# A change to a kernel

A Trainium2 kernel in raw Bass. Each change is traced through the code before it is run; then its result is given, and at the end why.

## The inputs

From the reference program:

~~~python
D_MODEL = 1024
BATCH = 1
SEQ = 256
DEPTH = 2
D_MIX = D_MODEL
RET_HEADS = 4
RET_HEAD_DIM = 128
RET_WIDTH = RET_HEADS * RET_HEAD_DIM
RET_CHUNK = 128
GDN_HEADS = 4
GDN_HEAD_DIM = 128
GDN_WIDTH = GDN_HEADS * GDN_HEAD_DIM
GDN_CHUNK = 64
CONV_K = 5
D_FF = 2816
MEM_LEN = 256
XATTN_HEADS = 4
XATTN_HEAD_DIM = D_MODEL // XATTN_HEADS
ROPE_BASE = 10000.0
NORM_EPS = 1e-6
N_SUBLAYERS = 4
IN_COLS = 4 * RET_WIDTH + 4 * GDN_WIDTH + 4 * GDN_HEADS
IN_SPLITS = (RET_WIDTH, 2 * RET_WIDTH, 3 * RET_WIDTH, 4 * RET_WIDTH,
             4 * RET_WIDTH + 3 * GDN_WIDTH, 4 * RET_WIDTH + 4 * GDN_WIDTH,
             4 * RET_WIDTH + 4 * GDN_WIDTH + 2 * GDN_HEADS)
DEPTH_2 = 1
SSM_EXPAND = 2
SSM_D_INNER = SSM_EXPAND * D_MODEL
SSM_HEAD_DIM = 64
SSM_N_HEADS = SSM_D_INNER // SSM_HEAD_DIM
SSM_N_GROUPS = 4
SSM_D_STATE = 128
SSM_CONV = 4
SSM_CHUNK = 128
SSM_CONV_DIM = SSM_D_INNER + 2 * SSM_N_GROUPS * SSM_D_STATE
ATT_HEAD_DIM = 128
ATT_HEADS_PER_GROUP = 4
def setup_inputs(seed=0):
    out = dict(first_inputs(seed))
    for name, value in second_inputs(seed + 1).items():
        if name != "x":
            out[name + "_2"] = value
    return out
def setup_inputs(seed=0):
    import zlib
    import numpy as np
    out = dict(_drawn_inputs(seed))
    spreads = {}
    factors = {'gdn_norm': 3.676,
     'norm_mix_2': 3.123,
     'b_gate_2': 22.393,
     'conv_b_2': 8.0,
     'd_skip_2': 30.528,
     'ssm_norm_2': 5.119,
     'norm_ffn_2': 3.335}
    for name, (base, spread) in spreads.items():
        noise = np.random.default_rng([zlib.crc32(name.encode()), seed]).standard_normal(out[name].shape)
        drawn = base * np.exp(spread * noise) if base else spread * noise
        out[name] = __import__('jax').numpy.asarray(drawn.astype(out[name].dtype))
    for name, factor in factors.items():
        out[name] = (out[name] * factor).astype(out[name].dtype)
    return out
~~~

## The kernel

This version passes the check below. Parts that the changes do not touch are left out, as marked.

~~~python
from contextlib import ExitStack
import numpy as np
import concourse.bass as bass
from concourse import mybir
F32 = mybir.dt.float32
F32R = mybir.dt.float32r
I32 = mybir.dt.int32
AF = mybir.ActivationFunctionType
ALU = mybir.AluOpType
AX = mybir.AxisListType.X
P = 128
SEQ = 256
NT = SEQ // P
D = 1024
KT = D // P
FF = 2816
CH = FF // 256
# ... lines 18 to 24 left out
FFN_UNITS = 3 * CH
# ... lines 26 to 85 left out
    def count(self, name, k=1):
        self.n[name] = self.n.get(name, 0) + k
        return self.n[name]
# ... lines 89 to 92 left out
def build(nc, a, out):
    ctx = ExitStack()
    with ctx:
        def sb(name, shape, dt=F32):
            return ctx.enter_context(nc.sbuf_tensor(name, shape, dt))
        class Sems(dict):
            def __missing__(self, name):
                self[name] = ctx.enter_context(nc.semaphore(name))
                return self[name]
        sems = Sems()
        whi = [sb(f"whi{i}", [P, UNIT], F32R) for i in range(RING)]
        land0 = nc.sbuf_base
        sb("landing", [P, LAND * UNIT])
        raw = [nc.alloc_sbuf_tensor_at(f"raw{i}", [P, UNIT], F32, offset=land0 + 4 * UNIT * i) for i in range(LAND)]
        wlo = [nc.alloc_sbuf_tensor_at(f"wlo{i}", [P, UNIT], F32R, offset=land0 + 4 * UNIT * i) for i in range(LAND)]
# ... lines 108 to 114 stand in the diff
        sb("h_region", [P, 2048])
        hT = [nc.alloc_sbuf_tensor_at(("hT_hi", "hT_lo")[i], [P, 4, SEQ], F32R, offset=h_base + 4096 * i) for i in range(2)]
        lowerT = nc.alloc_sbuf_tensor_at("lowerT", [P, 16, P], F32, offset=h_base)
        rows = sb("rows", [P, 3, D])
        cst = sb("cst", [P, C_LEN])
        lvl = sb("lvl", [P, 2 * LEVELS * P], mybir.dt.bfloat16)
        msk4 = sb("msk4", [P, 4, P], mybir.dt.bfloat16)
        small = sb("small", [P, 488])
# ... lines 123 to 129 stand in the diff
        LI = cst[:, C_LI:C_LI + P]
        def view(off, *dims):
            n = int(np.prod(dims))
            v = arena[:, off:off + n]
            if len(dims) == 2:
                return v.rearrange("p (a b) -> p a b", a=dims[0])
            if len(dims) == 3:
                return v.rearrange("p (a b c) -> p a b c", a=dims[0], b=dims[1])
# ... lines 138 to 143 stand in the diff
        ub = view(6192, NT, D)
        tmpn = view(8240, NT, D)
        junk = view(10288, D)
        memx = view(11312, NT, D)
        sq = view(0, 8, 256)
        cout = view(3120, 12, 256)
        rqT = view(6192, 4, 256)
        rkT = view(7216, 4, 256)
# ... lines 152 to 155 left out
        kx = view(11312, KT, 256)
# ... lines 157 to 176 left out
        ab = [hT[i][:, 0, 0:P] for i in range(2)]
        abT = view(2560, SEQ)
        qx = view(0, KT, 256)
# ... lines 180 to 210 left out
        mixed = view(4096, KT, 256)
# ... lines 212 to 220 left out
        wdt = [hT[i][:, 0, :] for i in range(2)]
# ... lines 222 to 228 left out
        block = ctx.enter_context(nc.Block())
        @block.sync
        def _(sp):
# ... lines 232 to 241 left out
            for n in range(3, N_UNITS):
                if n >= LAND:
                    sp.wait_ge(sems["unit_done"], n - LAND + 1)
# ... lines 245 to 250 left out
        def _(pool):
# ... lines 252 to 267 left out
            for n in range(N_UNITS):
                pool.wait_ge(sems["w_hi"], p.count("w_hi"))
                for c in range(0, UNIT, UNIT // 4):
                    k = slice(c, c + UNIT // 4)
                    r = pool.tensor_tensor(wlo[n % LAND][:, k], raw[n % LAND][:, k], whi[n % RING][:, k].bitcast(F32),
                                           ALU.subtract)
                r.then_inc(sems["w_lo"], 1)
                if n - 17 in mix0:
                    pool.wait_ge(sems["unit_done"], n - 1)
# ... lines 277 to 283 left out
        def _(act):
            p = Prog(act)
            state = {"split": 0, "row": 0}
            def fn(o, i, f, **k):
                return act.activation(o, i, f, **k)
            def split(k=1):
                for _ in range(k):
                    n = state["split"]
                    if n >= N_UNITS:
                        return
                    s, b = n % RING, n % LAND
                    act.wait_ge(sems[f"raw_landed{b}"], p.count(f"raw_landed{b}", 16))
                    if n >= RING:
                        act.wait_ge(sems["unit_done"], p.value("unit_done", n - RING + 1))
                    fn(whi[s][:], raw[b][:], AF.Copy).then_inc(sems["w_hi"], 1)
                    state["split"] += 1
            def split_to(u):
                split(max(0, min(u + RING, N_UNITS) - state["split"]))
# ... lines 302 to 324 left out
            def post_root(t, half, last):
                def rows_ready(h):
                    if 2 * t + h < 3:
                        act.wait_ge(sems["rows_done"], p.count("rows_done"))
                    else:
                        act.wait_ge(sems["unit_done"], last + 1)
# ... lines 331 to 342 left out
            def u_hi(t):
                for h in range(2):
                    b = 4 + 2 * t + h
                    act.wait_ge(sems[f"act_bank{b}"], p.count(f"act_bank{b}"))
                    fn(uT[0][:, 4 * h:4 * h + 4, t * P:(t + 1) * P], bank[b][:, :].rearrange("p (a b) -> p a b", a=4), AF.Copy)\
                        .then_inc(sems["u_hi"], 1)
            def boundary(half, last):
# ... lines 350 to 356 left out
                split()
                u_hi(1)
                split()
            def hi_parts(dst, banks):
                for n, b in enumerate(banks):
                    act.wait_ge(sems[f"act_bank{b}"], p.count(f"act_bank{b}"))
                    fn(dst[0][:, 2 * n:2 * n + 2, :], bank[b][:, :].rearrange("p (a b) -> p a b", a=2), AF.Copy)\
                        .then_inc(sems["hi_part"], 1)
            def ffn(u0, memory=False, late=None):
                for c in range(CH):
# ... lines 367 to 387 stand in the diff
                        row()
                    if c == CH - 3 and late:
                        late()
                return u0 + 32
            row()
            act.wait_ge(sems["eps_set"], p.count("eps_set"))
            root_table()
            def rotary_tables():
                act.wait_ge(sems["angle"], p.count("angle"))
# ... lines 397 to 401 left out
                fn(cosT[:, :], cosT[:, :], AF.Copy, scale=-2.0, bias=1.0).then_inc(sems["trig"], 1)
# ... lines 403 to 407 left out
            def memory_hi(t, b0):
                for h in range(2):
                    b = b0 + h
                    act.wait_ge(sems[f"act_bank{b}"], p.count(f"act_bank{b}"))
                    fn(mT[0][:, 4 * h:4 * h + 4, t * P:(t + 1) * P], bank[b][:, :].rearrange("p (a b) -> p a b", a=4), AF.Copy)\
                        .then_inc(sems["mem_hi"], 1)
            for L in range(DEPTH):
                base = L * LAYER_UNITS
                if L == 0:
                    first_root(0)
                    split()
                    u_hi(0)
                    first_root(1)
                    split()
                    u_hi(1)
                    split(2)
# ... lines 424 to 426 left out
                act.dma_start(memx, a["mem"]).then_inc(sems["mem_in"], 16)
# ... lines 428 to 436 left out
                def tok_out(j, b):
                    u = m0 + (j if j < 2 else j + 10)
                    act.wait_ge(sems["unit_done"], u + 1)
                    bv = bank[b][:, :].rearrange("p (a b) -> p a b", a=2)
                    if j < 2:
                        fn(rv[:, :, j * 256:(j + 1) * 256], bv, AF.Copy).then_inc(sems["tok_out"], 1)
                    else:
                        fn(osb[:, :, (j - 2) * 256:(j - 1) * 256], bv, AF.Silu).then_inc(sems["tok_out"], 1)
                    split_to(u + 1)
                act.wait_ge(sems["small_in"], p.count("small_in", 16))
                fn(ab[0], small[:, S_AB:S_AB + P], AF.Copy).then_inc(sems["ab_hi"], 1)
# ... lines 448 to 452 left out
                def conv_out(g):
                    act.wait_ge(sems["conv"], p.count("conv", 2))
                    r = fn(cout[:, 4 * g:4 * g + 4, :], cout[:, 4 * g:4 * g + 4, :], AF.Silu)
# ... lines 456 to 460 left out
                for j in range(6):
                    act.wait_ge(sems["unit_done"], m0 + 2 + j + 1)
# ... lines 463 to 486 left out
                def swap(j):
                    u = m0 + 8 + j
                    act.wait_ge(sems["unit_done"], p.value("unit_done", u + 1))
# ... lines 490 to 492 left out
                    fn(sw[j % 2][0:64], bv[64:128], AF.Copy)
                    fn(sw[j % 2][64:128], bv[0:64], AF.Copy).then_inc(sems["swapped"], 1)
# ... lines 495 to 515 left out
                def memory_out(n):
                    u = m0 + 16 + n
                    b = memory_bank[n]
                    act.wait_ge(sems["unit_done"], p.value("unit_done", u + 1))
                    fn(kx[:, 2 * n:2 * n + 2, :] if n < 4 else vx[n - 4],
                       bank[b][:, :].rearrange("p (a b) -> p a b", a=2), AF.Copy)\
# ... lines 522 to 525 left out
                for l in range(FIRST_LEVEL, LAST_LEVEL + 1):
                    for h in range(HEADS):
                        b = product_bank[h]
                        act.wait_ge(sems[f"act_bank{b}"], p.count(f"act_bank{b}"))
                        fn(DT[h], bank[b][:, :].rearrange("p (a b) -> p a b", a=4), AF.Copy)\
# ... lines 531 to 537 left out
                for j in range(4):
                    b = product_bank[j]
                    act.wait_ge(sems[f"act_bank{b}"], p.count(f"act_bank{b}"))
                    fn((ktok if j < 2 else vtok)[:, j % 2, :], bank[b][:, :], AF.Copy).then_inc(sems[f"act_read{b}"], 1)
# ... lines 542 to 548 left out
                for h in range(HEADS):
                    b = step_bank(1, h)
                    act.wait_ge(sems[f"act_bank{b}"], p.count(f"act_bank{b}"))
                    fn(LM[h][:, 0:2, :], bank[b][:, 0:256].rearrange("p (a b) -> p a b", a=2), AF.Copy)\
# ... lines 553 to 572 left out
                def query_out(h):
                    u = m0 + 28 + h
                    act.wait_ge(sems["unit_done"], p.value("unit_done", u + 1))
                    fn(qx[:, 2 * h:2 * h + 2, :], bank[h][:, :].rearrange("p (a b) -> p a b", a=2), AF.Copy)\
# ... lines 577 to 579 left out
                def exponentials_x(h):
                    act.wait_ge(sems["xmax"], p.count("xmax"))
                    nm = st[:, 12 + 2 * h:14 + 2 * h]
                    fn(nm, nm, AF.Copy, scale=-1.0 / 16)
# ... lines 584 to 593 left out
                def probs_out_x(h):
                    b = (0, 1, 4, 5)[h]
                    act.wait_ge(sems[f"act_bank{b}"], p.count(f"act_bank{b}"))
                    fn(pxT[h % 2], bank[b][:, :].rearrange("p (a b) -> p a b", a=2), AF.Copy)\
                        .then_inc(sems[f"act_read{b}"], 1)
                def head_hi_x(h):
                    act.wait_ge(sems[f"act_bank{4 + h}"], p.count(f"act_bank{4 + h}"))
                    fn(uT[0][:, 2 * h:2 * h + 2, :], bank[4 + h][:, :].rearrange("p (a b) -> p a b", a=2), AF.Copy)\
                        .then_inc(sems["hi_part"], 1)
                split_to(m0 + 28)
                for h in range(2):
                    act.wait_ge(sems["unit_done"], m0 + 28 + h + 1)
                    fn(qtok[h], bank[h][:, :].rearrange("p (a b) -> p a b", a=2), AF.Copy).then_inc(sems["q_tok"], 1)
                split_to(m0 + 30)
                for h in range(2):
                    act.wait_ge(sems[f"act_bank{h}"], p.count(f"act_bank{h}"))
                    fn(qx[:, 2 * h:2 * h + 2, :], bank[h][:, :].rearrange("p (a b) -> p a b", a=2), AF.Copy)\
# ... lines 611 to 648 left out
            fn(wdt[0], small[:, Z_WD:Z_WD + 256], AF.Copy).then_inc(sems["wdt_hi"], 1)
            def conv_in(g, j):
                u = b2 + 5 * g + j + (0 if g else 2)
                act.wait_ge(sems["unit_done"], p.value("unit_done", u + 1))
# ... lines 653 to 658 left out
            def conv_silu(g, part):
                act.wait_ge(sems["conv"], p.count("conv", 1 if part else 2))
                v = cout2[g % 2][:, 4:6, :] if part else cout2[g % 2][:, 0:4, :]
                fn(v, v, AF.Silu).then_inc(sems["conv_silu"], 1)
            def z_out(g, j):
                u = b2 + 5 * g + (3 + j if g else j)
                act.wait_ge(sems["unit_done"], u + 1)
                fn(zg[:, :, j * 256:(j + 1) * 256], half2((z_bank if g else first_z_bank)[j]), AF.Silu)\
# ... lines 667 to 682 left out
            for g in range(SSM_GROUPS):
# ... lines 684 to 691 left out
                for c in range(2):
                    b = (1, 7)[c]
                    act.wait_ge(sems[f"act_bank{b}"], p.count(f"act_bank{b}"))
                    fn(xs[:, c, :], bank[b][:, :], AF.Copy).then_inc(sems["xs_out"], 1)
                if g < SSM_GROUPS - 1:
                    conv_in(g + 1, 0)
                else:
                    act.wait_ge(sems["unit_done"], p.value("unit_done", att0 + 1))
                    split_to(att0 + 1)
                act.wait_ge(sems["act_bank0"], p.count("act_bank0"))
                fn(Ssb, bank[0][:, :], AF.Copy).then_inc(sems["act_read0"], 1)
                for hp in range(4):
                    if hp == 2 and g < SSM_GROUPS - 1:
                        conv_in(g + 1, 1)
                    elif hp == 2:
                        act.wait_ge(sems["unit_done"], p.value("unit_done", att0 + 2))
# ... lines 708 to 713 left out
                else:
                    act.wait_ge(sems["unit_done"], p.value("unit_done", att0 + 3))
# ... lines 716 to 720 left out
            def swap(pr, j):
                u = att0 + 9 * pr + j
                act.wait_ge(sems["unit_done"], p.value("unit_done", u + 1))
# ... lines 724 to 726 left out
                fn(sw2[j % 2][0:64], bv[64:128], AF.Copy)
                fn(sw2[j % 2][64:128], bv[0:64], AF.Copy).then_inc(sems["swapped"], 1)
                split_to(u + 1)
            def value_out(pr, g):
                u = att0 + 9 * pr + 6 + g
                act.wait_ge(sems["unit_done"], p.value("unit_done", u + 1))
                fn(va[:, g], half2((6, 7, 6)[g]), AF.Copy).then_inc(sems["tok_out"], 1)
                split_to(u + 1)
            def gate_out(j):
                u = att0 + 18 + j
                act.wait_ge(sems["unit_done"], p.value("unit_done", u + 1))
# ... lines 738 to 750 left out
            def probs_out():
                for g in range(3):
                    b = (6, 7, 0)[g]
                    act.wait_ge(sems[f"act_bank{b}"], p.count(f"act_bank{b}"))
                    fn(PTb[:, g], half2(b), AF.Copy).then_inc(sems["probs_T"], 1)
            def head_out(pr, hh):
                act.wait_ge(sems["act_bank3"], p.count("act_bank3"))
                fn(hT[0][:, 2 * pr + hh, :], bank[3][:, 0:SEQ], AF.Copy).then_inc(sems["hi_part"], 1)
# ... lines 759 to 792 left out
            for n in range(4):
                act.wait_ge(sems["mixed"], p.count("mixed"))
                fn(uT[0][:, 2 * n:2 * n + 2, :], mixed[:, 2 * n:2 * n + 2, :], AF.Copy).then_inc(sems["hi_part"], 1)
# ... lines 796 to 803 left out
        def _(dve):
# ... lines 805 to 812 left out
            def pre_scale(t, w):
# ... lines 814 to 817 left out
                for h in range(2):
                    c = slice(h * 512, (h + 1) * 512)
                    stt(ub[:, t, c], x[:, t, c], r, w[:, c], ALU.mult, ALU.mult).then_inc(sems["u_ready"], 1)
            def u_lo(t, h):
                b = 4 + 2 * t + h
                dve.wait_ge(sems["u_hi"], p.count("u_hi"))
                o = (slice(None), slice(4 * h, 4 * h + 4), slice(t * P, (t + 1) * P))
                tt(uT[1][o], bank[b][:, :].rearrange("p (a b) -> p a b", a=4), uT[0][o].bitcast(F32), ALU.subtract)\
# ... lines 826 to 836 left out
            def post_add(t, h):
                c = slice(h * 512, (h + 1) * 512)
                stt(x[:, t, c], bank[2 * t + h][:, :], st[:, 46 + t:47 + t], x[:, t, c], ALU.mult, ALU.add)\
                    .then_inc(sems[f"x_part{2 * t + h}"], 1)
            def row_add(t, h, last):
                c = slice(h * 512, (h + 1) * 512)
                if 2 * t + h < 3:
                    dve.wait_ge(sems["rows_done"], p.count("rows_done"))
                else:
                    dve.wait_ge(sems["unit_done"], last + 1)
                tt(x[:, t, c], bank[2 * t + h][:, :], x[:, t, c], ALU.add).then_inc(sems[f"x_part{2 * t + h}"], 1)
# ... lines 848 to 862 left out
                u_lo(1, 1)
                p.skip("rows_done", 3)
            def lo_parts(dst, banks):
                for n, b in enumerate(banks):
                    dve.wait_ge(sems["hi_part"], p.count("hi_part"))
                    k = slice(2 * n, 2 * n + 2)
                    tt(dst[1][:, k, :], bank[b][:, :].rearrange("p (a b) -> p a b", a=2), dst[0][:, k, :].bitcast(F32),
                       ALU.subtract).then_inc(sems[f"dve_read{b}"], 1)
            def ffn(u0, memory=False, tables=None):
# ... lines 872 to 888 stand in the diff
                        tables()
            dve.memset(st[:, 60:61], EPS)
            dve.memset(st[:, 61:62], 4 * EPS)
            dve.memset(st[:, 0:60], 0.0).then_inc(sems["eps_set"], 1)
            def rotary_angles():
                dve.wait_ge(sems["cst_in"], p.count("cst_in", 16))
                dve.wait_ge(sems["pos_in"], p.count("pos_in", 16))
                dve.tensor_copy(turns, posi)
                dve.drain()
                ts(angle, turns, cst[:, C_INV:C_INV + 1], None, ALU.mult)
                dve.drain()
                ts(turns, angle, float(1.0 / TWO_PI), 12582912.0, ALU.mult, ALU.add)
                dve.drain()
                ts(turns, turns, 12582912.0, None, ALU.subtract)
# ... lines 903 to 906 left out
                for c in (c1, c2, c3):
                    stt(angle, turns, -c, angle, ALU.mult, ALU.add)
# ... lines 909 to 922 left out
            def memory_lo(t, b0):
                for h in range(2):
                    o = (slice(None), slice(4 * h, 4 * h + 4), slice(t * P, (t + 1) * P))
                    dve.wait_ge(sems["mem_hi"], p.count("mem_hi"))
                    tt(mT[1][o], bank[b0 + h][:, :].rearrange("p (a b) -> p a b", a=4), mT[0][o].bitcast(F32), ALU.subtract)\
                        .then_inc(sems[f"dve_read{b0 + h}"], 1)
            for L in range(DEPTH):
# ... lines 930 to 949 left out
                tt(ab[1], small[:, S_AB:S_AB + P], ab[0].bitcast(F32), ALU.subtract).then_inc(sems["ab_lo"], 1)
                rel = cst[:, C_REL:C_REL + 512].rearrange("p (a b) -> p a b", a=2)
                for h in range(HEADS):
# ... lines 953 to 955 left out
                    tt(dret[h], dret[h], sw[h % 2], ALU.subtract).then_inc(sems["ret_arg"], 1)
                    dve.drain()
                def convolve(j):
                    dve.wait_ge(sems["center_tap"], p.count("center_tap"))
                    for k in (0, 1, 3, 4):
                        n0, n1 = max(0, 2 - k), min(SEQ, SEQ + 2 - k)
                        for i in range(2):
                            o = cout[:, 2 * j + i, n0:n1]
                            r = stt(o, bank[2 + j][:, i * SEQ + n0 + k - 2:i * SEQ + n1 + k - 2], cv[:, 2 * j + i, k:k + 1], o,
                                    ALU.mult, ALU.add)
# ... lines 966 to 968 left out
                def rotate(j):
# ... lines 970 to 975 left out
                    tt(dst, bv, sw[j % 2], ALU.add).then_inc(sems["rotated"], 1)
# ... lines 977 to 984 left out
                def decay_arg(h):
                    b = (3, 4, 7, 7)[h]
                    dve.wait_ge(sems[f"dve_bank{b}"], p.count(f"dve_bank{b}"))
                    for i in range(4):
                        c, dr = i % 2, i // 2
                        r = ts(DT[h][:, i, :], bank[b][:, i * P:(i + 1) * P], gat[:, c, 24 + 4 * dr + h:25 + 4 * dr + h],
                               0.0, ALU.subtract, ALU.min)
# ... lines 992 to 1008 left out
                def ret_center(t):
# ... lines 1010 to 1012 left out
                    dve.tensor_reduce(m, ot, AX, ALU.add)
                    dve.drain()
                    stt(ot, m[:, :, None].to_broadcast((P, 4, P)), -1.0 / P, ot, ALU.mult, ALU.add)\
# ... lines 1016 to 1025 left out
                tt(gat[:, :, 0:8], abk[:, :, 0:8], dtb, ALU.add)
# ... lines 1027 to 1032 left out
                for j in range(4):
                    dve.wait_ge(sems["l2_scale"], p.count("l2_scale"))
                    k = slice(2 * j, 2 * j + 2)
# ... lines 1036 to 1038 left out
                tt(gat[:, :, 0:8], gat[:, :, 0:8], gat[:, :, 8:16], ALU.add)
                ts(gat[:, :, 16:24], gat[:, :, 16:24], 1.0, None, ALU.add)
# ... lines 1041 to 1050 left out
                tt(gat[:, :, 40:48], bc[:, :, 8:16], gat[:, :, 24:32], ALU.subtract).then_inc(sems["dve_read2"], 1)
# ... lines 1052 to 1069 left out
                for g in range(4):
                    q = slice(32 * g, 32 * g + 32)
# ... lines 1072 to 1078 left out
                for i, v in enumerate((lanes[:, :, 16:32], flipped[:, 0:16, :], flipped[:, 16:32, :])):
                    dve.drain()
                    stt(lane_sum if i < 2 else lane_lower, v, lane[1 + i], lane_sum, ALU.mult, ALU.add)
                for j in range(BASE - 1):
# ... lines 1083 to 1089 left out
                    tt(o, o, w, ALU.subtract)
# ... lines 1091 to 1095 left out
                for g in range(4):
                    q = slice(32 * g, 32 * g + 32)
                    dve.transpose(inverse[0][q, :, q].rearrange("p i (q x) -> p x i q", q=2), lanes[q])
                dve.drain()
                for h in range(HEADS):
                    k = slice(4 * h, 4 * h + 4)
# ... lines 1102 to 1104 left out
                for l in range(FIRST_LEVEL, LAST_LEVEL + 1):
                    for h in range(HEADS):
                        b = update_bank[h]
                        dve.wait_ge(sems[f"dve_bank{b}"], p.count(f"dve_bank{b}"))
                        for dr in range(2):
                            o = blocks(transposed(h, dr), l, 1 - dr)
                            r = tt(o, o, compact(bank[b], dr, l), ALU.subtract)
# ... lines 1112 to 1172 left out
                for h in range(HEADS):
# ... lines 1174 to 1176 left out
                    tt(ov, ov, DT[h][:, 0:2, :], ALU.add).then_inc(sems["gdn_out"], 1)
# ... lines 1178 to 1199 left out
                def head_lo_x(h):
                    dve.wait_ge(sems["hi_part"], p.count("hi_part"))
                    tt(uT[1][:, 2 * h:2 * h + 2, :], bank[4 + h][:, :].rearrange("p (a b) -> p a b", a=2),
                       uT[0][:, 2 * h:2 * h + 2, :].bitcast(F32), ALU.subtract).then_inc(sems[f"dve_read{4 + h}"], 1)
# ... lines 1204 to 1219 left out
            tt(wdt[1], small[:, Z_WD:Z_WD + 256], wdt[0].bitcast(F32), ALU.subtract).then_inc(sems["wdt_lo"], 1)
# ... lines 1221 to 1242 left out
            for g in range(SSM_GROUPS):
                if g == 0:
# ... lines 1245 to 1254 left out
                    tt(gs[:, :, 128:160], bc[:, :, 32:64], gs[:, :, 64:96], ALU.subtract).then_inc(sems["dve_read1"], 1)
# ... lines 1256 to 1301 left out
                for c in range(2):
                    b = (1, 7)[c]
                    dve.wait_ge(sems[f"dve_bank{b}"], p.count(f"dve_bank{b}"))
                    tt(ytmp[:, c, :], bank[b][:, :], ytmp[:, c, :], ALU.add).then_inc(sems[f"dve_read{b}"], 1)
# ... lines 1306 to 1319 left out
            def rotate(pr, j):
# ... lines 1321 to 1326 left out
                tt((qa, ka)[kind][:, g], rt2[j % 2], sw2[j % 2], ALU.add).then_inc(sems["rotated"], 1)
# ... lines 1328 to 1335 left out
            for pr in range(2):
# ... lines 1337 to 1355 left out
                tt(by_pattern(gat[:, :, 24:30]), by_pattern(gat[:, :, 18:24]), M[:, :, None, :].to_broadcast((P, 2, 3, 2)),
                   ALU.subtract).then_inc(sems["lse_rel"], 1)
# ... lines 1358 to 1388 left out
            for c in range(4):
                dve.wait_ge(sems["unit_done"], p.value("unit_done", b2 + 46 + 2 * c + 2))
# ... lines 1391 to 1394 left out
            for half in range(2):
                dve.wait_ge(sems["unit_done"], p.value("unit_done", b2 + 54 + half + 1))
                for n in (2 * half, 2 * half + 1):
# ... lines 1398 to 1400 left out
                    tt(mixed[:, 2 * n:2 * n + 2, :], mixed[:, 2 * n:2 * n + 2, :], mixt, ALU.add).then_inc(sems["mixed"], 1)
                dve.drain()
                for n in (2 * half, 2 * half + 1):
                    dve.wait_ge(sems["hi_part"], p.count("hi_part"))
                    k = slice(2 * n, 2 * n + 2)
                    tt(uT[1][:, k, :], mixed[:, k, :], uT[0][:, k, :].bitcast(F32), ALU.subtract).then_inc(sems["mixed_lo"], 1)
# ... lines 1407 to 1430 left out
        def _(pe):
            p = Prog(pe)
            state = {"unit": 0, "ffn": 0}
# ... lines 1434 to 1444 left out
            def unit():
                n = state["unit"]
                pe.wait_ge(sems["w_lo"], p.count("w_lo"))
                state["unit"] += 1
                return whi[n % RING], wlo[n % LAND]
            def proj_T(b, reader, src, wait=False, between=None):
                if wait:
                    pe.wait_ge(sems[last_reader[b]], p.count(last_reader[b]))
                    del last_reader[b]
                acquire(b, reader)
                w = unit()
                for j in range(2):
                    for k in range(KT):
                        c = slice(k * 256 + j * P, k * 256 + (j + 1) * P)
                        r = mm3(bank[b][:, j * SEQ:(j + 1) * SEQ], (w[0][:, c], w[1][:, c]),
                                (src[0][:, k, :], src[1][:, k, :]), k == 0, k == KT - 1)
                    if between and j == 0:
                        between()
                r.then_inc(sems["unit_done"], 1)
            def proj_tok(b, reader, src):
                acquire(b, reader)
                w = unit()
                for t in range(NT):
                    for k in range(KT):
                        c = slice(k * 256, (k + 1) * 256)
                        tk = slice(t * P, (t + 1) * P)
                        r = mm3(bank[b][:, t * 256:(t + 1) * 256], (src[0][:, k, tk], src[1][:, k, tk]),
                                (w[0][:, c], w[1][:, c]), k == 0, k == KT - 1)
                r.then_inc(sems["unit_done"], 1)
            def half_rows(w, src, k0, t, h, first=False, last=False):
                for k in range(2):
                    c = slice(k * D + h * 512, k * D + (h + 1) * 512)
                    tk = slice(t * P, (t + 1) * P)
# ... lines 1478 to 1480 left out
            def proj_rows(src, k0, first=False):
                w = unit()
# ... lines 1483 to 1487 left out
                r.then_inc(sems["unit_done"], 1)
            def last_rows(src, k0, ready):
                w = [unit()]
                for t in range(NT):
                    for j in range(2):
                        if t == 0:
                            ready[j]()
                            if j:
                                w.append(unit())
# ... lines 1497 to 1500 left out
                        if t == 1 and j == 0:
                            r.then_inc(sems["unit_done"], 1)
                r.then_inc(sems["unit_done"], 1)
# ... lines 1504 to 1512 left out
            def hi_phase(w, b, t, arriving=False, late=False):
                o = bank[b][:, t * SEQ:(t + 1) * SEQ]
                for k in range(KT):
                    if arriving and k % 4 == 0:
                        pe.wait_ge(sems["u_hi"], p.count("u_hi"))
                    c = slice(k * 256, (k + 1) * 256)
# ... lines 1519 to 1522 left out
            def weights_lo_phase(w, b, t):
                o = bank[b][:, t * SEQ:(t + 1) * SEQ]
                pe.wait_ge(sems["w_lo"], p.count("w_lo"))
                for k in range(KT):
                    r = pe.matmul(o, uT[0][:, k, t * P:(t + 1) * P], w[1][:, k * 256:(k + 1) * 256], start=False, stop=k == KT - 1)
            def lo_phase(w, b, t, arriving=False, late=False):
                o = bank[b][:, t * SEQ:(t + 1) * SEQ]
                for k in range(KT):
# ... lines 1531 to 1534 left out
                    c = slice(k * 256, (k + 1) * 256)
                    r = pe.matmul(o, uT[1][:, k, t * P:(t + 1) * P], w[0][:, c], start=False,
                                  stop=k == KT - 1 and not late)
                return r
            def first_pair(banks, readers):
                a, b = banks
                u_transposes(0)
                if state["unit"] == 0:
                    wa, wb = (whi[0], wlo[0]), (whi[1], wlo[1])
                    state["unit"] = 2
# ... lines 1545 to 1553 left out
                else:
                    wa = unit()
                    acquire(a, readers[0])
                    hi_phase(wa, a, 0, True)
                    wb = unit()
# ... lines 1559 to 1565 left out
                lo_phase(wa, a, 1, True).then_inc(sems["unit_done"], 1)
                lo_phase(wb, b, 1).then_inc(sems["unit_done"], 1)
# ... lines 1568 to 1578 left out
            def split_ready(banks=(4, 5, 6, 7)):
                for b in banks:
                    pe.wait_ge(sems[f"dve_read{b}"], p.count(f"dve_read{b}"))
                    del last_reader[b]
            def memory_transposes(t, b0):
                pe.wait_ge(sems["mem_u"], p.count("mem_u"))
                for h in range(2):
                    last_reader[b0 + h] = f"dve_read{b0 + h}"
                    for k in range(4):
# ... lines 1588 to 1593 stand in the diff
                def h_ready():
                    pe.wait_ge(sems["h_lo"], p.count("h_lo"))
                def first_h():
                    pe.wait_ge(sems["ff_product"], n * CH + 1)
                    for j in range(2):
                        for t in range(NT):
                            r = pe.transpose(bank[0][:, j * SEQ + t * P:j * SEQ + (t + 1) * P],
                                             h0[:, t * SEQ + j * P:t * SEQ + (j + 1) * P], ident)
                    r.then_inc(sems["act_bank0"], 1)
# ... lines 1603 to 1614 stand in the diff
                            for b in (0, 1):
                                last_reader.pop(b, None)
                        proj_rows(hT, 2 - 2 * q, c == 1)
                q = (CH - 1) % 2
                last_rows(hT, (2 - 2 * q, 2 * q), (h_ready, h_ready))
            def part_ready(b):
                pe.wait_ge(sems[f"dve_read{b}"], p.count(f"dve_read{b}"))
                del last_reader[b]
            pe.wait_ge(sems["ident_in"], 16)
            for L in range(DEPTH):
# ... lines 1625 to 1628 left out
                for j in range(2):
                    proj_T(2 + j, "conv", uT)
                pe.wait_ge(sems["ab_lo"], p.count("ab_lo"))
                acquire(0, "dve")
                for k in range(KT):
                    c = slice(k * 16, (k + 1) * 16)
                    r = mm3(bank[0][0:16, 0:SEQ], (ab[0][:, c], ab[1][:, c]), (uT[0][:, k, :], uT[1][:, k, :]),
                            k == 0, k == KT - 1)
                r.then_inc(sems["dve_bank0"], 1)
                for j in range(2, 4):
                    proj_T(2 + j, "conv", uT)
# ... lines 1640 to 1643 left out
                for j in range(4, 6):
                    proj_T(2 + j, "conv", uT)
# ... lines 1646 to 1679 left out
                def key_products(h):
                    b = (5, 2)[h % 2]
                    acquire(b, "dve")
                    for i in range(4):
                        c = i % 2
                        ck = slice(c * P, (c + 1) * P)
# ... lines 1686 to 1688 left out
                proj_T(0, "rotated", uT)
                proj_T(1, "rotated", uT)
# ... lines 1691 to 1700 left out
                proj_T(6, "rotated", uT)
# ... lines 1702 to 1704 left out
                proj_T(7, "rotated", uT)
# ... lines 1706 to 1726 left out
                def memory_half(n):
                    v, half = n // 2, n % 2
                    b = memory_bank[v]
                    if half == 0:
                        acquire(b, "act")
                        unit()
                    n_unit = state["unit"] - 1
                    w = whi[n_unit % RING], wlo[n_unit % LAND]
                    for k in range(KT):
                        if v < 4:
                            c = slice(k * 256 + half * P, k * 256 + (half + 1) * P)
                            r = mm3(bank[b][:, half * SEQ:(half + 1) * SEQ], (w[0][:, c], w[1][:, c]),
                                    (mT[0][:, k, :], mT[1][:, k, :]), k == 0, k == KT - 1)
                        else:
                            c = slice(k * 256, (k + 1) * 256)
                            tk = slice(half * P, (half + 1) * P)
                            r = mm3(bank[b][:, half * 256:(half + 1) * 256], (mT[0][:, k, tk], mT[1][:, k, tk]),
                                    (w[0][:, c], w[1][:, c]), k == 0, k == KT - 1)
                    if half == 1:
                        r.then_inc(sems["unit_done"], 1)
# ... lines 1747 to 1792 left out
                for h in range(HEADS):
                    hc = slice(h * P, (h + 1) * P)
# ... lines 1795 to 1811 left out
                for h in range(HEADS):
# ... lines 1813 to 1816 left out
                    for q in range(2):
                        for dr in range(2):
                            cB = slice((1 - dr) * P, (2 - dr) * P)
# ... lines 1820 to 2047 left out
            for c in range(4):
                for half in range(2):
# ... lines 2050 to 2061 left out
                    r.then_inc(sems["unit_done"], 1)
            for half in range(2):
# ... lines 2064 to 2072 left out
                r.then_inc(sems["unit_done"], 1)
# ... lines 2074 to 2184 left out
~~~

## The check

Each version is built for the chip and then run in the instruction-level simulator with its race detector on. The run must end, and the outputs must be finite and agree with the reference within bounds. A version can fail by a data race, a semaphore race, a deadlock, NaN or inf, wrong values, a read of memory that it has not written, or a refusal by the build. The simulator fills memory that was never written with NaN and refuses most reads of bytes that still belong to an earlier tile.

## Change 1, to the kernel above

~~~diff
--- before.py
+++ after.py
@@ -108,7 +108,8 @@
         x = sb("x", [P, NT, D])
         u_base = nc.sbuf_base
         sb("u_region", [P, 4096])
-        uT = [nc.alloc_sbuf_tensor_at(("uT_hi", "uT_lo")[i], [P, KT, SEQ], F32R, offset=u_base + 8192 * i) for i in range(2)]
+        uT_pair = nc.alloc_sbuf_tensor_at("uT_pair", [P, 2, KT, SEQ], F32R, offset=u_base)
+        uT = [uT_pair[:, i, :, :] for i in range(2)]
         inverse = [nc.alloc_sbuf_tensor_at(f"inverse{i}", [P, 16, P], F32, offset=u_base + 8192 * i) for i in range(2)]
         mT = [sb("memT_hi", [P, KT, SEQ], F32R), sb("memT_lo", [P, KT, SEQ], F32R)]
         h_base = nc.sbuf_base
@@ -123,7 +124,11 @@
         st = sb("st", [P, 64])
         A = 15616
         arena = sb("arena", [P, A])
-        bank = [ctx.enter_context(nc.psum_tensor(f"bank{i}", [P, 512], F32)) for i in range(8)]
+        bank = [ctx.enter_context(nc.psum_tensor(f"bank{i}", [P, 512], F32)) for i in range(4)]
+        gate_up = [ctx.enter_context(nc.psum_tensor(n, [P, 2, 512], F32)) for n in ("gate_banks", "up_banks")]
+        bank += [gate_up[i // 2][:, i % 2, :] for i in range(4)]
+        left = [g[:, :, 0:SEQ] for g in gate_up]
+        right = [g[:, :, SEQ:2 * SEQ] for g in gate_up]
         ident = cst[:, C_IDENT:C_IDENT + P]
         ones = cst[:, C_ONES:C_ONES + P]
         UI = cst[:, C_UI:C_UI + P]
@@ -138,6 +143,8 @@
             return v
         sg = [view(0 + 512 * i, 512) for i in range(2)]
         h0 = view(1024, 512)
+        sg2 = [v.rearrange("p (a b) -> p a b", a=2) for v in sg]
+        gate_r, up_r = view(2048, 2, SEQ), view(2560, 2, SEQ)
         posi = view(13360, 256).bitcast(I32)
         turns, angle = view(13616, 256), view(13872, 256)
         lvl_f32 = view(14128, 2 * LEVELS * P)
@@ -367,21 +374,28 @@
                     q = c % 2
                     g = u0 + (3 * c - 1 if c else 0)
                     act.wait_ge(sems["unit_done"], g + 1)
-                    fn(sg[q], bank[4 + 2 * q if c else 0][:, :], AF.Silu).then_inc(sems["silu_gate"], 1)
+                    if 0 < c < CH - 1:
+                        fn(gate_r, right[0], AF.Copy).then_inc(sems["gate_right"], 1)
+                        split()
+                        act.wait_ge(sems["gate_sum"], p.count("gate_sum"))
+                        fn(sg[q], sg[q], AF.Silu).then_inc(sems["silu_gate"], 1)
+                        act.wait_ge(sems["unit_done"], g + 2)
+                        fn(up_r, right[1], AF.Copy).then_inc(sems["up_right"], 1)
+                    else:
+                        fn(sg[q], bank[4 if c else 0][:, :], AF.Silu).then_inc(sems["silu_gate"], 1)
                     split()
                     if memory and c in (3, 4):
-                        memory_hi(c - 3, (4, 6)[c - 3])
+                        memory_hi(c - 3, 4)
                     if c:
                         act.wait_ge(sems["ff_product"], p.count("ff_product"))
                     else:
                         p.skip("ff_product")
                         act.wait_ge(sems["act_bank0"], p.count("act_bank0"))
-                    h = bank[5 + 2 * q if c else 0][:, :]
-                    fn(hT[0][:, 2 * q:2 * q + 2, :], h.rearrange("p (a b) -> p a b", a=2), AF.Copy)\
-                        .then_inc(sems["h_hi"], 1)
+                    h = left[1] if 0 < c < CH - 1 else bank[5 if c else 0][:, :].rearrange("p (a b) -> p a b", a=2)
+                    fn(hT[0][:, 2 * q:2 * q + 2, :], h, AF.Copy).then_inc(sems["h_hi"], 1)
                     if c == CH - 1:
                         root_table()
-                    split(2 if 0 < c < CH - 1 else 1)
+                    split()
                     if memory and c == 1:
                         memory_roots()
                     if c == 4 and memory:
@@ -872,17 +886,27 @@
                 for c in range(CH):
                     q = c % 2
                     up = u0 + (3 * c if c else 1)
+                    if 0 < c < CH - 1:
+                        dve.wait_ge(sems["gate_right"], p.count("gate_right"))
+                        tt(sg2[q], left[0], gate_r, ALU.add).then_inc(sems["gate_sum"], 1)
+                        dve.wait_ge(sems["up_right"], p.count("up_right"))
+                        tt(left[1], left[1], up_r, ALU.add)
+                        dve.drain()
+                        dve.wait_ge(sems["silu_gate"], p.count("silu_gate"))
+                        h = left[1]
+                        tt(h, sg2[q], h, ALU.mult).then_inc(sems["ff_product"], 1)
+                    else:
+                        dve.wait_ge(sems["silu_gate"], p.count("silu_gate"))
+                        dve.wait_ge(sems["unit_done"], up + 1)
+                        up_b = bank[5 if c else 1][:, :]
+                        tt(up_b if c else h0, sg[q], up_b, ALU.mult).then_inc(sems["ff_product"], 1)
+                        h = (up_b if c else bank[0][:, :]).rearrange("p (a b) -> p a b", a=2)
+                    dve.drain()
                     if memory and c in (3, 4):
-                        memory_lo(c - 3, (4, 6)[c - 3])
-                    dve.wait_ge(sems["silu_gate"], p.count("silu_gate"))
-                    dve.wait_ge(sems["unit_done"], up + 1)
-                    up_b = bank[5 + 2 * q if c else 1][:, :]
-                    tt(up_b if c else h0, sg[q], up_b, ALU.mult).then_inc(sems["ff_product"], 1)
-                    dve.drain()
+                        memory_lo(c - 3, 4)
                     dve.wait_ge(sems["h_hi"], p.count("h_hi"))
-                    h = up_b if c else bank[0][:, :]
-                    tt(hT[1][:, 2 * q:2 * q + 2, :], h.rearrange("p (a b) -> p a b", a=2),
-                       hT[0][:, 2 * q:2 * q + 2, :].bitcast(F32), ALU.subtract).then_inc(sems["h_lo"], 1)
+                    tt(hT[1][:, 2 * q:2 * q + 2, :], h, hT[0][:, 2 * q:2 * q + 2, :].bitcast(F32), ALU.subtract)\
+                        .then_inc(sems["h_lo"], 1)
                     if memory and c == 1:
                         memory_scale()
                     if c == 4 and tables:
@@ -1588,6 +1612,17 @@
                         f = (4 * h + k) * P
                         r = pe.transpose(bank[b0 + h][:, k * P:(k + 1) * P], ub[:, t, f:f + P], ident)
                     r.then_inc(sems[f"act_bank{b0 + h}"], 1)
+            def proj_wide(b, between=None):
+                w = unit()
+                for j in range(2):
+                    o = bank[b + j]
+                    for k in range(KT):
+                        c = slice(k * 256 + j * P, k * 256 + (j + 1) * P)
+                        pe.matmul(o, w[0][:, c], uT_pair[:, :, k, :], start=k == 0, stop=False)
+                        r = pe.matmul(o[:, 0:SEQ], w[1][:, c], uT[0][:, k, :], start=False, stop=k == KT - 1)
+                    if between and j == 0:
+                        between()
+                r.then_inc(sems["unit_done"], 1)
             def ffn(memory=False):
                 n = state["ffn"]
                 state["ffn"] += 1
@@ -1603,12 +1638,22 @@
                 first_pair((0, 1), (None, None))
                 for c in range(1, CH):
                     q = c % 2
-                    mem = memory and c in (3, 4)
-                    proj_T(4 + 2 * q, None, uT, memory and c in (4, 5), first_h if c == 1 else None)
-                    if mem:
-                        pe.wait_ge(sems["h_lo"], n * CH + c)
-                        memory_transposes(c - 3, (4, 6)[c - 3])
-                    proj_T(5 + 2 * q, None, uT, wait=memory and c in (4, 5))
+                    if memory and c in (4, 5):
+                        part_ready(4)
+                        part_ready(5)
+                    elif c > 1:
+                        pe.wait_ge(sems["gate_sum"], p.count("gate_sum"))
+                    if c < CH - 1:
+                        proj_wide(4, first_h if c == 1 else None)
+                        if c > 1:
+                            pe.wait_ge(sems["h_lo"], n * CH + c)
+                        proj_wide(6)
+                    else:
+                        proj_T(4, None, uT)
+                        proj_T(5, None, uT)
+                    if memory and c in (3, 4):
+                        pe.wait_ge(sems["gate_sum"], p.count("gate_sum"))
+                        memory_transposes(c - 3, 4)
                     if c < CH - 1:
                         h_ready()
                         if c == 1:
~~~

### Trace

1. The diff, hunk by hunk.
 - `uT_pair` [P,2,KT,SEQ] at `u_base`; `uT[i]` becomes a view of it.
 - PSUM: `bank[0..3]` single, `gate_banks` and `up_banks` [P,2,512]; `bank[4..7]` become views; `left`/`right` are the 256-column halves.
 - Arena views: `sg2` on `sg`, `gate_r` at 2048..2560, `up_r` at 2560..3072.
 - ACT `ffn`: middle chunks copy the right halves; semaphores `gate_right`, `gate_sum`, `up_right`; memory banks become 4 and 5 for both t; splits move.
 - DVE `ffn`: sums, then product in `left[1]`; `memory_lo` moves behind the product.
 - PE: `proj_wide`; gate in banks 4,5, up in 6,7; waits on `gate_sum`, `h_lo`, `part_ready`.

2. Layout. `uT_pair` is 2·8·256·4 = 16384 bytes, exactly `u_region` (4096 words). Half 1 starts at 8192, where `uT_lo` stood. The halves stay F32R, so `.bitcast(F32)` on slices still yields the same bytes. Each [P,2,512] F32 tensor is 4096 bytes, two whole banks, and `bank[4+i] = gate_up[i // 2][:, i % 2, :]` gives 4,5 to gate and 6,7 to up. The eight banks total 16 KiB, as before.

3. `proj_wide` arithmetic. For j=0, k=0: `pe.matmul(o, w[0][:, c], uT_pair[:, :, k, :], start=k == 0, stop=False)` streams 2·256 = 512 columns into one bank: the limit the Trainium skill gives for a matmul. Left holds w_hi·u_hi, right w_hi·u_lo. Then `w[1]`·`uT[0]` goes to columns 0..255 with start=False. Does the accumulating flag work? The first matmul cleared the bank's bits and set all 512 columns, so the second adds; k=1..7 add to both halves. Left plus right is hi·hi + lo·hi + hi·lo, the three products that the `hi_phase`, `weights_lo_phase` and `lo_phase` functions also form. The right half's last matmul carries stop=False; the Trainium skill (PSUM) says `last_mm` has no observable effect. How the builder views the flat 512-column output against the [2,256] operand is not printed; the element counts agree.

4. Operands of the new instructions. `tt(sg2[q], left[0], gate_r, ...)`, `tt(left[1], left[1], up_r, ...)`, `tt(h, sg2[q], h, ...)` and the `hT[1]` subtraction each take one PSUM tensor input, within the one-PSUM-input rule of the Trainium skill's PSUM page. PSUM writes are fp32. An operand spanning two banks is a free-dimension pattern [2 at step 512, 256].

5. First trip, c=1. PE finishes `first_pair`, whose t=1 `lo_phase` needs the whole of `uT[1]`, hence the `u_lo` reads of banks 4..7. Thus those banks are free despite the dropped `acquire`. `proj_wide(4, first_h)` fills bank 4, runs `first_h` after j=0 as `proj_T` did, then fills 5. `first_h` waits `ff_product` ≥ n·11+1, from chunk 0, whose path does not need chunk 1. The no-wait `proj_wide(6)` follows.

6. Gate handoff at c=2. ACT: `unit_done` g+1, copy `right[0]`, `gate_right`. DVE waits it, reads `left[0]` and `gate_r`, writes `sg2`, `gate_sum`. PE takes `gate_sum` before `proj_wide(4)` of c=3. Could PE overwrite `right[0]` while ACT reads? `gate_sum` follows `gate_right`, so both reads are over. Can ACT refill `gate_r` too early? ACT itself waited on `gate_sum`. The in-place Silu also follows it.

7. Up handoff. ACT waits `g + 2`, copies `right[1]`, `up_right`; DVE adds, `dve.drain()`, waits `silu_gate`, multiplies, `ff_product`. ACT copies `left[1]` to `hT[0]`, `h_hi`; DVE drains and subtracts, `h_lo`. PE's next `proj_wide(6)` waits `h_lo` ≥ n·11+c, which is chunk c−1 finished. `up_r` reuse: ACT writes it after `ff_product` of the previous chunk, whose product sits behind the drain after the add. No bank is touched by two engines at once on these edges.

8. Counts. `gate_sum` rises for c=1..9: 9 per call. PE without memory waits at c=2..10: 9. With memory: top waits at c=2,3 and 6..10 are 7, plus two before `memory_transposes` at c=3,4: 9. At c=3 the values are 2 then 3, at c=4 only 4, at c=6 it is 5. They match the needed chunks. ACT and DVE counts go 9 for 9 as well; `silu_gate`, `ff_product`, `h_lo` still rise 11 times.

9. Memory chunks, as a deadlock question. c=3: PE does gate, up, waits `gate_sum`=3, transposes into 4,5, signals `act_bank4`,`act_bank5`. ACT reaches `memory_hi(0, 4)` after `up_right`. DVE has already issued `ff_product` before `memory_lo`, so neither blocks the other. `memory_lo` increments `dve_read4/5`; PE's `part_ready` takes both at c=4. `mem_u` comes from chunk 1's `memory_scale`. The same loop at c=4 closes at c=5. No cycle.

10. Splits. Middle chunks still make three, ends two. The first moves before the Silu but is still after unit g; the second comes after the up unit instead of after `h_hi`. The units they may wait for, up(c) and down(c−1), need nothing from ACT beyond what precedes them: up(c) needs `h_lo` of c−1, and `gate_sum` needs the copy already issued. The ring depth is left out.

11. Last trip, c=10. `proj_T(4)`, `proj_T(5)` follow `gate_sum` of 9, so 4 and 5 are free; ACT reads bank 4, DVE bank 5. `sg[0]` was last read at c=8, before `gate_sum` of 9. Afterwards `last_rows` waits the last `h_lo`, freeing 4..7. `hT` reuse: chunk c writes follow up(c), later than down(c−2).

12. New arena bytes. `gate_r` and `up_r` cover 2048..3072, clear of `sg`, `h0` (to 1536), `ub` (6192), `memx` (11312) and the angle buffers. `abT` at 2560 belongs to the mixing phase. The placement of `cosT` and some other views is left out, so a live buffer there cannot be excluded; ACT writes both copies before DVE reads them.

13. Weighing. The riskiest new access is the single-buffered rewrite of banks 4..7; `gate_sum` closes the gate pair and the `h_lo` wait on `n * CH + c` closes the up pair. No fault appears in the printed lines. What remains open is an unseen arena tenant and the builder's view of the wide operand. The forecast is a pass.

Verdict before the run: it passes the check (chance of passing: 77 in 100).

### Result

The version passed the check. It also gave the right result on a Trainium2 chip.

## Why change 1 passed

A near version read memory that it had not written, or went out of bounds:

~~~text
RuntimeError: Attempt to read data for sbuf tensor uT_pair_61 (id: 25) accessed memory that's potentially conflicting with
  - uT_hi_59 (line 111, 
~~~

From that version to this one:

~~~diff
--- before.py
+++ after.py
@@ -109,6 +109,6 @@
         u_base = nc.sbuf_base
         sb("u_region", [P, 4096])
-        uT = [nc.alloc_sbuf_tensor_at(("uT_hi", "uT_lo")[i], [P, KT, SEQ], F32R, offset=u_base + 8192 * i) for i in range(2)]
         uT_pair = nc.alloc_sbuf_tensor_at("uT_pair", [P, 2, KT, SEQ], F32R, offset=u_base)
+        uT = [uT_pair[:, i, :, :] for i in range(2)]
         inverse = [nc.alloc_sbuf_tensor_at(f"inverse{i}", [P, 16, P], F32, offset=u_base + 8192 * i) for i in range(2)]
         mT = [sb("memT_hi", [P, KT, SEQ], F32R), sb("memT_lo", [P, KT, SEQ], F32R)]
~~~

The easiest place to break is the new operand in `proj_wide`: `pe.matmul(o, w[0][:, c], uT_pair[:, :, k, :], ...)` streams the hi and lo halves together, 2·256 = 512 columns, under the name `uT_pair`. The writers use other names: `u_hi` writes `uT[0]` and `u_lo` writes `uT[1]`. What keeps the read right is `uT = [uT_pair[:, i, :, :] for i in range(2)]`, which makes both writes land in the tensor that the matmul reads.

The near version differs only there. It allocates `uT_hi` and `uT_lo` as separate tensors at `u_base + 8192 * i` and `uT_pair` over the same 16384 bytes. Its message reports a read of `uT_pair_61` that conflicts with `uT_hi_59`; the text is cut after that name and its line 111, where the near version allocates `uT`, and the reading instruction is not named. It is likely the wide matmul, the only printed direct use of `uT_pair`.

The deciding rule is the check's own, borne out by the message: most reads under one tensor of bytes last written under another are refused. Equal addresses are not enough. Whether the near version would give right values on a chip is not run; its addresses are the same.

The trace in hindsight. One detail of step 5 is false: the t=1 `lo_phase` does not need the whole of `uT[1]`, since it reads only `uT[1][:, k, t * P:(t + 1) * P]`, the second 128 tokens, which `u_lo` takes from banks 6 and 7. That banks 4 and 5 are free can come from the t=0 half, whose `lo_phase` calls are in left-out lines; the conclusion stands with the pass. The other steps hold. Step 3 supports the pass by showing that the two column halves hold the three products, with 512 columns in one bank. Step 1 noted that `uT[i]` becomes a view and step 2 counted 16384 bytes, but step 2 closed on layout and equal bytes; neither asked under which name the bytes are written before the wide read, which is the near version's fault. Step 13 named a different riskiest access.

The result settles step 3's doubt about the [2,256] operand against a flat 512-column output: the build accepted it, and the chip gave the right result. Steps 5, 9, 10 and 12 rest partly on left-out lines, and the ring depth and some arena views remain unseen.

To carry over. When a change reads two existing buffers through one new spanning tensor, check that the last write of those bytes before each such read goes through that same tensor or a view of it; matching addresses do not satisfy this simulator.
